# A change to a kernel

A Trainium2 kernel in Tile. Each change is traced through the code before it is run; then its result is given, and at the end why.

## The inputs

From the reference program:

~~~python
D_MODEL = 1024
BATCH = 1
SEQ = 2048
DEPTH = 1
HEAD_DIM = 64
ATT_WIDTH = D_MODEL // 2
N_ATT_HEADS = ATT_WIDTH // HEAD_DIM
DIL_PATTERNS = ((128, 1), (512, 4), (2048, 16))
POOL_WIDTH = D_MODEL - ATT_WIDTH
POOL_WINDOWS = (2, 4, 8, 16)
N_POOL_GROUPS = len(POOL_WINDOWS)
POOL_GROUP_DIM = POOL_WIDTH // N_POOL_GROUPS
IN_WIDTH = 3 * ATT_WIDTH + POOL_WIDTH
MIX_WIDTH = ATT_WIDTH + POOL_WIDTH
D_FF = ((8 * D_MODEL // 3 + 127) // 128) * 128
CONV_WIDTH = 3
PLE_DIM = 256
EPS = 1e-6
kernel_name = "hybrid_dilated_attn_multiscale_pool_block"
_drawn_inputs = setup_inputs
def setup_inputs(seed: int = 0) -> dict:
    key = jax.random.key(seed)
    ks = jax.random.split(key, 20)
    f32 = jnp.float32
    def nrm(k, shape, scale):
        return jax.random.normal(k, shape, f32) * scale
    return {
        "x": nrm(ks[0], (BATCH, SEQ, D_MODEL), 1.0),
        "p": nrm(ks[1], (DEPTH, BATCH, SEQ, PLE_DIM), 1.0),
        "ln_mix": 1.0 + nrm(ks[2], (DEPTH, D_MODEL), 0.02),
        "w_in": nrm(ks[3], (DEPTH, D_MODEL, IN_WIDTH), D_MODEL ** -0.5),
        "pool_w": nrm(ks[4], (DEPTH, N_POOL_GROUPS, POOL_GROUP_DIM, POOL_GROUP_DIM), POOL_GROUP_DIM ** -0.5),
        "pool_scale": 1.0 + nrm(ks[5], (DEPTH, POOL_WIDTH), 0.1),
        "w_out": nrm(ks[6], (DEPTH, MIX_WIDTH, D_MODEL), MIX_WIDTH ** -0.5),
        "ln_ffn": 1.0 + nrm(ks[7], (DEPTH, D_MODEL), 0.02),
        "w_up": nrm(ks[8], (DEPTH, D_MODEL, 2 * D_FF), D_MODEL ** -0.5),
        "conv_w": nrm(ks[9], (DEPTH, CONV_WIDTH, 2 * D_FF), CONV_WIDTH ** -0.5),
        "conv_b": nrm(ks[10], (DEPTH, 2 * D_FF), 0.02),
        "w_down": nrm(ks[11], (DEPTH, D_FF, D_MODEL), D_FF ** -0.5),
        "ln_ple": 1.0 + nrm(ks[12], (DEPTH, D_MODEL), 0.02),
        "w_ple_gate": nrm(ks[13], (DEPTH, D_MODEL, D_MODEL), D_MODEL ** -0.5),
        "w_ple": nrm(ks[14], (DEPTH, PLE_DIM, D_MODEL), PLE_DIM ** -0.5),
        "ln_final": 1.0 + nrm(ks[15], (D_MODEL,), 0.02),
    }
def setup_inputs(seed=0):
    import zlib
    import numpy as np
    out = dict(_drawn_inputs(seed))
    spreads = {}
    factors = {'ln_mix': 4.524, 'ln_ffn': 4.694, 'conv_b': 4.798, 'ln_ple': 8.0, 'ln_final': 2.861}
    for name, (base, spread) in spreads.items():
        noise = np.random.default_rng([zlib.crc32(name.encode()), seed]).standard_normal(out[name].shape)
        drawn = base * np.exp(spread * noise) if base else spread * noise
        out[name] = __import__('jax').numpy.asarray(drawn.astype(out[name].dtype))
    for name, factor in factors.items():
        out[name] = (out[name] * factor).astype(out[name].dtype)
    return out
~~~

## The kernel

This version passes the check below. Parts that the changes do not touch are left out, as marked.

~~~python
import math
from contextlib import ExitStack
import concourse.bass as bass
import concourse.tile as tile
from concourse import mybir
from concourse.masks import make_identity
from concourse._compat import with_exitstack
F32 = mybir.dt.float32
F32R = mybir.dt.float32r
AF = mybir.ActivationFunctionType
ALU = mybir.AluOpType
PSUM = bass.MemoryType.PSUM
DRAM = bass.MemoryType.DRAM
P = 128
D = 1024
KD = D // P
S = 2048
H = 8
DH = 64
NPAIR = H // 2
FF = 2816
NF = FF // P
CH = 512
NCH = S // CH
NQ = S // P
PLE = 256
KP = PLE // P
EPS = 1e-6
BIG = 3.0e38
QSCALE = -(DH ** -0.5)
WINDOWS = (2, 4, 8, 16)
V_MIX, V_FFN, V_PLE, V_FIN = 0, 8, 16, 24
V_PS = 32
V_CW = 36
V_CB = V_CW + 3 * 2 * NF
V_N = V_CB + 2 * NF
CFG = {"tt": 2, "ee": 2, 'ord': [['B', 0], ['M', 0], ['N', 0], ['S', 1], ['o', 7], ['F', 0], ['h', 2], ['nm', 0], ['fm', 0], ['l', 2], ['T', 1], ['V', 6], ['W', 6], ['ne', 0], ['fe', 0]], 'perm': [3, 2, 1, 0], 'fp': [[0], [1], [2], [3]], 'np': [[0, -1], [1], [2], [3]], 'm': [9, 10, 13, 4, 6, 7]}
class Shared:
    pass
def fp(ap):
    return ap.bitcast(F32)
def rdma(nc, dst, src):
    nc.sync.dma_start(fp(dst) if dst.dtype == F32R else dst, fp(src) if src.dtype == F32R else src)
class Ticker:
    def __init__(self):
        self.todo = []
    def later(self, n, fn):
        self.todo.append([n, fn])
    def tick(self):
        due = []
        for e in self.todo:
            e[0] -= 1
            if e[0] <= 0:
                due.append(e)
        for e in due:
            self.todo.remove(e)
            e[1]()
    def flush(self):
        while self.todo:
            self.tick()
def split(nc, hi, lo, src, low=None):
    nc.scalar.copy(hi, src)
    (low or nc.gpsimd).tensor_tensor(lo, src, fp(hi), op=ALU.subtract)
def mm3(nc, ps, wh, wl, ah, al, first, last):
    nc.tensor.matmul(ps, wh, ah, start=first, stop=False)
    nc.tensor.matmul(ps, wh, al, start=False, stop=False)
    nc.tensor.matmul(ps, wl, ah, start=False, stop=last)
def rms_scale(nc, g, st, acc, n=CH):
    nj = n // P
    accs = acc if isinstance(acc, list) else [acc]
    for j in range(nj):
        for i, a in enumerate(accs):
            nc.tensor.matmul(
                st[:, j : j + 1], a[:, j * P : (j + 1) * P], g.ones, start=i == 0, stop=i == len(accs) - 1
            )
    return inv_root(nc, g, st, nj)
def inv_root(nc, g, st, nj):
    ms = g.tiny.tile([P, 4], F32, tag="ms", bufs=2, name="ms")
    nc.scalar.activation(ms[:, :nj], st[:, :nj], AF.Identity, bias=g.eps, scale=1.0 / D)
    pw = g.tiny.tile([P, 4], F32, tag="pw", bufs=8, name="pw")
    nc.gpsimd.tensor_tensor(pw[:, :nj], ms[:, :nj], g.mhalf[:, :nj], op=ALU.pow)
    return pw
def spread_prep(nc, g, pool, pw, n=CH):
    nj = n // P
    ph = g.tiny.tile([P, 4], F32R, tag="ph", bufs=2, name="ph")
    pl = g.tiny.tile([P, 4], F32, tag="pl", bufs=2, name="pl")
# ... lines 87 to 89 left out
    for part in (fp(ph), pl):
# ... lines 91 to 99 left out
def spread(nc, pool, g, bc, dgs, n=CH):
    nj = n // P
    for i, dg in enumerate(dgs):
        nc.tensor.matmul(bc[:, :n], g.onesr, dg[:, :nj].rearrange("p a b -> p (a b)"), start=i == 0, stop=i == 1)
    if pool is None:
        return bc
    inv = pool.tile([P, CH], F32, tag="inv", bufs=1, name="inv")
    nc.scalar.copy(inv[:, :n], bc[:, :n])
    return inv
def add_square(nc, pool, acc, src, first, nsq=1, tile=None, eng=None):
    n = src.shape[-1]
    if first:
        nc.scalar.activation(acc[:, :n], src, AF.Square)
    else:
        sq = fp(tile("sq")) if tile else pool.tile([P, CH], F32, tag="sq", bufs=nsq, name="sq")
        if eng:
            eng.tensor_tensor(sq[:, :n], src, src, op=ALU.mult)
        else:
            nc.scalar.activation(sq[:, :n], src, AF.Square)
        nc.vector.tensor_tensor(acc[:, :n], acc[:, :n], sq[:, :n], op=ALU.add)
def normed(nc, g, hi, lo, src, inv, col, eng=None):
    gain = g.vec[:, col : col + 1]
    (eng or nc.vector).tensor_tensor(src, src, inv, op=ALU.mult)
    nc.scalar.activation(hi, src, AF.Copy, scale=gain)
    nc.vector.scalar_tensor_tensor(lo, src, gain, fp(hi), op0=ALU.mult, op1=ALU.subtract)
ACFG = dict(nk=3, sc=5, ml=[[1,3,5,11],[1,3,5,7]], pq=[], ph=[1,2,4,8], fi=1, mn=[1,2],ld=4, lu=2, la=3, a0=1, low=[[[1, 0], [1, 1], [1, 1], [0, 0]], [[0, 0]] * 4, [[0, 0]] * 4], man=("PE", "ACT", "DVE", "POOL"))
EN = dict(PE=mybir.EngineType.PE, ACT=mybir.EngineType.Activation, DVE=mybir.EngineType.DVE, POOL=mybir.EngineType.Pool)
def phase_project(tc, g, xT, w_in, pool_w, rcnt):
    nc = tc.nc
    tk = g.ticker
    NZ, NV = 6, 3
    chunks = [(0, 256), (256, 256)] + [(t, CH) for t in range(CH, S, CH)]
    with ExitStack() as ctx:
        wres = ctx.enter_context(tc.tile_pool(name="a_w", bufs=1, reuse_waits="tile"))
        sb = ctx.enter_context(tc.tile_pool(name="a_sb", bufs=1, reuse_waits="tile"))
        psum = ctx.enter_context(tc.tile_pool(name="a_ps", bufs=6, space=PSUM, reuse_waits="tile"))
        psum1 = ctx.enter_context(tc.tile_pool(name="a_ps1", bufs=1, space=PSUM, reuse_waits="tile"))
        def small(name):
            return sb.tile([P, CH], F32, tag="raw", bufs=3, name=name)
        def zt(name):
            return sb.tile([P, CH], F32R, tag="z", bufs=NZ, name=name)
        def zpair(name, n):
            a = zt(name + "h")
            if 2 * n <= CH:
                return a[:, :n], a[:, n : 2 * n]
            return a[:, :n], zt(name + "l")[:, :n]
        g.f32r_tile = lambda pool: pool.tile([P, CH], F32R, tag="z", bufs=NZ, name="dg")
        def fetch(c, grp, k):
            i = (grp * KD + k) % 3 if c == 0 and grp < 3 else 0
            tag, bufs = (("raw", 3), ("wuh", 3), ("wul", 3))[i]
            raw = sb.tile([P, 512], F32R if i else F32, tag=tag, bufs=bufs, name=f"wr{grp}_{k}")
            raw = fp(raw) if i else raw
            nc.sync.dma_start(raw, w_in[k * P : (k + 1) * P, grp * 512 : (grp + 1) * 512])
            return raw
        def load_w(pool, raw, grp, k, tag, bufs, low=None):
            hi = pool.tile([P, 512], F32R, tag=tag + "h", bufs=bufs, name=f"wh{grp}_{k}")
            lo = pool.tile([P, 512], F32R, tag=tag + "l", bufs=bufs, name=f"wl{grp}_{k}")
            split(nc, hi, lo, raw, low)
            return hi, lo
        pw_h = sb.tile([P, 4, P], F32R, tag="pwh", name="pw_h")
        pw_l = sb.tile([P, 4, P], F32R, tag="pwl", name="pw_l")
        rc = sb.tile([P, 4, 16], F32, tag="rc", name="rc")
        tails = [sb.tile([P, 15], F32, tag=f"tail{q}", name=f"tail{q}") for q in range(4)]
        held = {}
        def loads(c):
# ... lines 165 to 167 left out
            st.acc = sb.tile([P, CH], F32, tag="acc", name="acc")
            for hf in range(2):
                xt = sb.tile([P, 4, CH], F32, tag="x", bufs=2, name=f"x{c}_{hf}")
# ... lines 171 to 178 left out
        def square(st, k):
            eng = nc.gpsimd if st is first and k % 2 else None
            add_square(nc, sb, st.acc, st.xs[k][:, : st.n], k == 0, 1, zt if st is first else None, eng)
        def scale(st):
            st.pw = rms_scale(nc, g, psum1.tile([P, CH], F32, tag="st", name="st"), st.acc, st.n)
            st.dgs = spread_prep(nc, g, sb, st.pw, st.n)
        def spread_(st):
            st.inv = spread(nc, None, g, psum1.tile([P, CH], F32, tag="st", name="bc"), st.dgs, st.n)[:, : st.n]
        def norm_a(st, k):
            xk = st.xs[k][:, : st.n]
            nc.vector.tensor_tensor(xk, xk, st.inv[:, : st.n], op=ALU.mult)
        def norm_b(st, k):
            hi = sb.tile([P, CH], F32R, tag="hnh", bufs=KD, name=f"hnh{k}")
            lo = sb.tile([P, CH], F32R, tag="hnl", bufs=KD, name=f"hnl{k}")
            n = st.n
            st.hn.append((hi[:, :n], lo[:, :n]))
            gain = g.vec[:, V_MIX + k : V_MIX + k + 1]
            nc.scalar.activation(hi[:, :n], st.xs[k][:, :n], AF.Copy, scale=gain)
            st.low = lambda: nc.vector.scalar_tensor_tensor(
                lo[:, :n], st.xs[k][:, :n], gain, fp(hi[:, :n]), op0=ALU.mult, op1=ALU.subtract
            )
# ... lines 200 to 203 left out
        def fetch_to(i):
            while fetched[0] < len(wants) and wants[fetched[0]][0] <= i:
                _, c, grp, k = wants[fetched[0]]
                raws[c, grp, k] = fetch(c, grp, k)
                fetched[0] += 1
# ... lines 209 to 229 left out
        for c, (t0, n) in enumerate(chunks):
# ... lines 231 to 233 left out
            for gi, grp in enumerate((0, 1, 2, 3) if not final else (0, 1, 3, 2)):
# ... lines 235 to 238 left out
                ps = [psum.tile([P, CH], F32, tag="b1", name=f"z{c}_{grp}_{j}") for j in range(nt)]
# ... lines 240 to 285 left out
                def by_inv():
                    if unscaled:
                        pu = ps[unscaled.pop(0)][:, :n]
                        nc.vector.tensor_tensor(pu, pu, inv, op=ALU.mult)
                by_inv()
                for j in range(nt):
# ... lines 292 to 313 left out
                    elif grp == 2:
                        vt = sb.tile([P, H, 2, DH], F32R, tag="vt", bufs=NV, name="vt")
# ... lines 316 to 333 left out
def by_residue(t):
    return t.rearrange("p (r j) -> p r j", r=4)
def residues(t, t0, n):
    c, j0 = t0 // CH, t0 % CH // 4
    return t[:, c, :, j0 : j0 + n // 4]
def pool_branch(nc, g, sb, psum, c, q, ps, t0, n, tail, rc, pw_h, pw_l, zpair, final):
    HALO = 15
    w = WINDOWS[q]
    cs = slice(t0, t0 + n)
    u = sb.tile([P, HALO + CH], F32, tag="u", bufs=3, name="u")
# ... lines 344 to 350 left out
    def means():
        cur, first, have, i = u, 0, 1, 0
        while have < w:
            nxt = sb.tile([P, HALO + CH], F32, tag=("sa", "sb")[i % 2], name="ws")
# ... lines 355 to 370 left out
        def rest():
            nc.vector.tensor_tensor(dlo, dl, fp(dh), op=ALU.subtract)
            g.ticker.later(1 if final else ACFG["fi"], lambda: finish(dh, dlo))
# ... lines 374 to 377 left out
    def finish(dh, dlo):
        py = psum.tile([P, CH], F32, tag="py", name="py")[:, :n]
        mm3(nc, py, pw_h[:, q, :], pw_l[:, q, :], dh, dlo, True, True)
        sc = g.vec[:, V_PS + q : V_PS + q + 1]
        hi, lo = zpair("m", n)
        def emit():
            nc.scalar.activation(hi, py, AF.Copy, scale=sc)
            nc.vector.scalar_tensor_tensor(lo, py, sc, fp(hi), op0=ALU.mult, op1=ALU.subtract)
            nc.gpsimd.dma_start(fp(g.mh[4 + q][:, cs]), fp(hi))
            nc.gpsimd.dma_start(fp(g.ml[4 + q][:, cs]), fp(lo))
        g.ticker.later(1, emit)
    g.ticker.later(ACFG["ml"][1 if final else 0][q], means)
def tokens(t, n):
    return t[:, n // 4, :, 32 * (n % 4) : 32 * (n % 4) + 32]
def two_tiles(t, n):
    c, m = divmod(n, 4)
    if m:
        return t[:, c, :, 32 * m - 32 : 32 * m + 32].rearrange("p r (b j) -> p b r j", b=2)
    flat = t.rearrange("p c r j -> p (c r j)")
    a = (c - 1) * CH + 96
    return flat[:, a : a + 2 * 416].rearrange("p (b s j) -> p b s j", b=2, j=32)[:, :, 0:13:4, :]
def phase_attention(tc, g, mx, near_b, far_b):
    nc = tc.nc
    NS = H * NQ
    with ExitStack() as ctx:
        sb = ctx.enter_context(tc.tile_pool(name="b_sb", bufs=1, reuse_waits="tile"))
        ps_n = ctx.enter_context(tc.tile_pool(name="b_n", bufs=1, space=PSUM, reuse_waits="tile"))
        ps_f = ctx.enter_context(tc.tile_pool(name="b_f", bufs=2, space=PSUM, reuse_waits="tile"))
        ps_t = ctx.enter_context(tc.tile_pool(name="b_t", bufs=2, space=PSUM, reuse_waits="tile"))
        ps_o = ctx.enter_context(tc.tile_pool(name="b_o", bufs=1, space=PSUM, reuse_waits="tile"))
        heads, steps, groups, pairs = {}, {}, {}, {}
        def load_qk(h):
# ... lines 410 to 412 left out
            t.qhh = sb.tile([P, S], F32R, tag="qhh", bufs=2, name=f"qhh{h}")
            t.qll = sb.tile([P, S], F32R, tag="qll", bufs=2, name=f"qll{h}")
            t.qr = t.qhh.rearrange("p (c r) -> p r c", r=4)
            t.qlr = t.qll.rearrange("p (c r) -> p r c", r=4)
            t.ks = sb.tile([P, NCH, 4, P], F32R, tag="ks", bufs=2, name=f"ks{h}")
            t.nb = sb.tile([P, 256], F32, tag="nb", bufs=2, name=f"nb{h}")
            t.fb = sb.tile([P, 512], F32, tag="fb", bufs=2, name=f"fb{h}")
# ... lines 420 to 427 left out
        def load_v(h):
# ... lines 429 to 433 left out
            for q in range(4):
                v1 = sb.tile([P, 4, P], F32R, tag="v1", bufs=7, name=f"v1_{h}_{q}")
                v3 = sb.tile([P, 4, P], F32R, tag="v3", bufs=6, name=f"v3_{h}_{q}")
# ... lines 437 to 441 left out
        def begin(s):
            h, n = divmod(s, NQ)
            if s % (2 * NQ) == 0:
                pt = pairs[h // 2] = Shared()
                pt.st1 = mx.tile([P, 2, 2, NQ], F32, tag="st1", bufs=2, name="st1")
                pt.st3 = mx.tile([P, 4, 2, 2, 4], F32, tag="st3", bufs=2, name="st3")
                pt.s1 = mx.tile([P, S], F32, tag="s1", bufs=2, name="s1")
                pt.s3 = mx.tile([P, 4, CH], F32, tag="s3", bufs=2, name="s3")
            st = steps[s] = Shared()
            st.n = n = n - n % 4 + CFG["perm"][n % 4]
            st.t, st.pt, st.e = heads[h], pairs[h // 2], h % 2
            st.r, st.i = divmod(n, 4)
            st.nb, st.nf = min(n, 1) + 1, st.i + 1
            st.wn, st.wf = st.nb * P, st.nf * P
            st.ns, st.fs = slice(256 - st.wn, 256), slice(256, 256 + st.wf)
            st.nm1, st.nm3 = st.pt.st1[:, 0, st.e, n : n + 1], st.pt.st3[:, st.r, 0, st.e, st.i : st.i + 1]
            st.d1, st.d3 = st.pt.st1[:, 1, st.e, n : n + 1], st.pt.st3[:, st.r, 1, st.e, st.i : st.i + 1]
            st.tt = sb.tile([P, 768], F32, tag="tt", bufs=CFG["tt"], name="tt")
            st.ee = sb.tile([P, 768], F32, tag="ee", bufs=CFG["ee"], name="ee")
        def far_scores(s):
            st = steps[s]
            t = st.t
            st.fv = ps_f.tile([P, CH], F32, tag="f", name="sf")[:, : st.wf]
            keys = t.ks[:, : st.nf, st.r, :]
            cl = slice(st.i * P, (st.i + 1) * P)
            nc.tensor.matmul(st.fv, t.qr[:, st.r, cl], keys, start=True, stop=False)
            nc.tensor.matmul(st.fv, t.qlr[:, st.r, cl], keys, start=False, stop=True)
        def near_scores(s):
            st = steps[s]
            t, n = st.t, st.n
            if s == 0:
                near_bank.append(ps_n.tile([P, CH], F32, tag="n", name="sn"))
            st.nv = near_bank[0][:, (s % 2) * 256 : (s % 2) * 256 + st.wn]
            keys = tokens(t.ks, n) if st.nb == 1 else two_tiles(t.ks, n)
            qs = slice(n * P, (n + 1) * P)
            nc.tensor.matmul(st.nv, t.qhh[:, qs], keys, start=True, stop=False, skip_group_check=True)
            nc.tensor.matmul(st.nv, t.qll[:, qs], keys, start=False, stop=True, skip_group_check=True)
        def near_max(s):
            st = steps[s]
            nc.vector.tensor_tensor_reduce(
                st.tt[:, st.ns], st.nv, st.t.nb[:, 256 - st.wn :], 1.0, BIG, ALU.add, ALU.min, st.nm1
            )
        def far_max(s):
            st = steps[s]
            nc.vector.tensor_tensor_reduce(
                st.tt[:, st.fs], st.fv, st.t.fb[:, 512 - st.wf :], 1.0, BIG, ALU.add, ALU.min, st.nm3
            )
        def near_exp(s):
            st = steps[s]
            nc.scalar.activation(st.ee[:, st.ns], st.tt[:, st.ns], AF.Exp, bias=st.nm1, scale=-1.0, accum_out=st.d1)
        def far_exp(s):
            st = steps[s]
            nc.scalar.activation(st.ee[:, st.fs], st.tt[:, st.fs], AF.Exp, bias=st.nm3, scale=-1.0, accum_out=st.d3)
        def turn(s):
            st = steps[s]
            st.tp = ps_t.tile([P, 1024], F32, tag="t", name="tp")
            for b in range(2 - st.nb, 2 + st.nf):
                bs = slice(b * P, (b + 1) * P)
                nc.tensor.transpose(st.tp[:, bs], st.ee[:, bs], g.ident)
        def high(s):
            if s % 4 == 0:
                gr = groups[s // 4] = Shared()
                gr.h = sb.tile([P, 24, P], F32R, tag="pth", bufs=2, name="pth")
                gr.l = sb.tile([P, 24, P], F32R, tag="ptl", bufs=2, name="ptl")
            gr, st = groups[s // 4], steps[s]
            a, z = 2 - st.nb, 2 + st.nf
            b0 = 6 * st.i
            st.src = st.tp[:, a * P : z * P]
            st.dh = gr.h[:, b0 + a : b0 + z, :].rearrange("p a b -> p (a b)")
            st.dl = gr.l[:, b0 + a : b0 + z, :].rearrange("p a b -> p (a b)")
            nc.scalar.copy(st.dh, st.src)
        def low(s):
            st = steps.pop(s)
            nc.vector.tensor_tensor(st.dl, st.src, fp(st.dh), op=ALU.subtract)
        def near_pv(gi, kbs, first):
            gr, t, q0 = groups[gi], heads[gi // 4], 4 * (gi % 4)
            for kb in kbs:
                if q0 + kb < 0:
                    continue
                m0, m1 = max(0, kb), min(3, kb + 1)
                b0, b1 = 6 * m0 + kb - m0 + 1, 6 * m1 + kb - m1 + 1
                kt = q0 + kb
                for pt in (gr.h, gr.l):
                    nc.tensor.matmul(
                        gr.o[:, m0 * P : (m1 + 1) * P],
                        t.v1[kt // 4][:, kt % 4, :],
                        pt[:, b0 : b1 + 1 : 5, :],
# ... lines 529 to 533 left out
        def far_pv(gi, kbs, first):
            gr, t = groups[gi], heads[gi // 4]
            for kb in kbs:
                for pt in (gr.h, gr.l):
                    nc.tensor.matmul(
                        gr.o[:, kb * P :],
                        t.v3[gi % 4][:, kb, :],
                        pt[:, 6 * kb + 2 + kb : 21 + kb : 6, :],
                        start=first,
# ... lines 543 to 546 left out
        def halves_sum(dst, o, e):
            mine = slice(DH * e, DH * e + DH)
            other = slice(DH * (1 - e), DH * (1 - e) + DH)
            ev = sb.tile([P, CH], F32, tag="ev", bufs=2, name="ev")
            nc.scalar.copy(ev[mine], o[other])
            nc.vector.tensor_tensor(dst, o[mine], ev[mine], op=ALU.add)
        def values(v):
            gi, part = v // 4, v % 4
            gr = groups[gi]
            if part % 2 == 0:
                gr.o = ps_o.tile([P, CH], F32, tag="o", name="o")
            if part < 2:
                far_pv(gi, CFG["fp"][2 * part], part == 0)
            else:
                near_pv(gi, CFG["np"][2 * part - 4], part == 2)
        def values_b(v):
            gi, part = v // 4, v % 4
            if part < 2:
                far_pv(gi, CFG["fp"][2 * part + 1], False)
            else:
                near_pv(gi, CFG["np"][2 * part - 3], False)
        def fold(v):
# ... lines 569 to 574 left out
            mine = slice(DH * e, DH * e + DH)
            if part == 1:
                halves_sum(pt.s3[mine, q, :], gr.o, e)
            else:
                halves_sum(pt.s1[mine, q * CH : (q + 1) * CH], gr.o, e)
                groups.pop(gi)
        def stats(s):
            if (s + 1) % (2 * NQ) == 0:
                pr = s // (2 * NQ)
                mix_stats(nc, g, mx, ps_t, pr, pairs[pr])
        def mix(s):
            for pr in range(NPAIR - 1):
                d = s - (pr + 1) * 2 * NQ
                if d == CFG["m"][0]:
                    mix_lift(nc, g, mx, pairs[pr])
                if d == CFG["m"][1]:
                    mix_weights(nc, g, mx, pr, pairs[pr])
                for c in range(NCH):
                    if d == CFG["m"][2] + CFG["m"][3] * c:
                        mix_fetch(nc, g, mx, nc.gpsimd, pr, pairs[pr], c)
                    if d == CFG["m"][2] + CFG["m"][3] * c + CFG["m"][4]:
                        mix_products(nc, g, mx, nc.gpsimd, pairs[pr], c)
                    if d == CFG["m"][2] + CFG["m"][3] * c + CFG["m"][5]:
                        mix_store(nc, g, mx, nc.gpsimd, nc.gpsimd, pr, pairs[pr], c)
        near_bank = []
        with tc.manual_schedule(engines=set(EN.values())):
# ... lines 601 to 620 left out
def mix_stats(nc, g, sb, psum, pr, pt):
    tp = psum.tile([P, 1024], F32, tag="t", name="tps")
    nc.tensor.transpose(tp[:64, :P], pt.st1.rearrange("p a e n -> p (a e n)"), g.ident)
    far = tp[:16, CH:].rearrange("p (c r) -> p r c", r=4)
    for r in range(4):
        nc.tensor.transpose(far[:, r, :], pt.st3[:, r].rearrange("p a e i -> p (a e i)"), g.ident)
    sx = sb.tile([64, P], F32, tag="sx", name="sx")
    nc.vector.tensor_copy(sx, tp[:64, :P])
    sy = sb.tile([16, CH], F32, tag="sy", name="sy")
    nc.vector.tensor_copy(sy, tp[:16, CH:])
    q = nc.gpsimd
    q.dma_start(g.std[pr], sx)
    q.dma_start(g.stf[pr], sy)
    pt.sn = sb.tile([P, 2, 2, 16], F32, tag="sn", name="sn")
    pt.sf = sb.tile([P, 2, 2, 16], F32, tag="sf", name="sf")
    q.dma_start(
        pt.sn.rearrange("p a e r -> p (a e) r"),
        g.std[pr].rearrange("(ae n) q -> ae (n q)", n=NQ).rearrange("ae (i r) -> i ae r", r=16),
    )
    q.dma_start(
        pt.sf.rearrange("p a e r -> p (a e) r"),
        g.stf[pr].rearrange("(ae n) q -> ae (n q)", n=4).rearrange("ae (i r) -> i ae r", r=16),
    )
def mix_lift(nc, g, sb, pt):
    sn, st3 = pt.sn, pt.sf
    lo = sb.tile([P, 2, 16], F32, tag="lo", name="lo")
    nc.vector.tensor_tensor(lo, sn[:, 0], st3[:, 0], op=ALU.min)
    pt.wts = sb.tile([P, 2, 2, 16], F32, tag="wts", name="wts")
    ex = sb.tile([P, 2, 2, 16], F32, tag="ex", name="ex")
    nc.vector.tensor_tensor(ex[:, 0], lo, sn[:, 0], op=ALU.subtract)
    nc.vector.tensor_tensor(ex[:, 1], lo, st3[:, 0], op=ALU.subtract)
    nc.scalar.activation(pt.wts, ex, AF.Exp)
def mix_weights(nc, g, sb, pr, pt):
    sn, st3, wts = pt.sn, pt.sf, pt.wts
    dn = sb.tile([P, 2, 2, 16], F32, tag="dn", name="dn")
    nc.vector.tensor_tensor(dn[:, 0], wts[:, 0], sn[:, 1], op=ALU.mult)
    nc.vector.tensor_tensor(dn[:, 1], wts[:, 1], st3[:, 1], op=ALU.mult)
    nc.vector.tensor_tensor(dn[:, 0], dn[:, 0], dn[:, 1], op=ALU.add)
    rs = sb.tile([P, 2, 16], F32, tag="rs", name="rs")
    nc.vector.reciprocal(rs, dn[:, 0])
    nc.vector.tensor_tensor(wts, wts, rs[:, None, :, :].to_broadcast([P, 2, 2, 16]), op=ALU.mult)
    nc.gpsimd.dma_start(
        g.wd[pr].rearrange("ae (i r) -> i ae r", r=16), wts.rearrange("p a e r -> p (a e) r")
    )
def mix_fetch(nc, g, sb, q, pr, pt, c, bufs=NCH):
    cs = slice(c * CH, (c + 1) * CH)
    wb = []
    for a in range(2):
        w = sb.tile([P, CH], F32, tag=f"wb{a}", bufs=bufs, name=f"wb{a}")
        q.dma_start(w, g.wd[pr][2 * a : 2 * a + 2, None, cs].to_broadcast([2, DH, CH]))
        wb.append(w)
    pt.__dict__.setdefault("wb", {})[c] = wb
def mix_products(nc, g, sb, eng, pt, c):
    cs = slice(c * CH, (c + 1) * CH)
    wb = pt.wb.pop(c)
    m1 = sb.tile([P, CH], F32, tag="m1", bufs=1, name="m1")
    m3 = sb.tile([P, CH], F32, tag="m3", bufs=1, name="m3")
    eng.tensor_tensor(m1, pt.s1[:, cs], wb[0], op=ALU.mult)
    eng.tensor_tensor(
        m3.rearrange("p (i r) -> p i r", r=4),
        pt.s3.rearrange("p r i -> p i r")[:, c * P : c * P + P, :],
        wb[1].rearrange("p (i r) -> p i r", r=4),
        op=ALU.mult,
    )
    eng.tensor_tensor(m1, m1, m3, op=ALU.add)
    pt.m1 = m1
def mix_split(nc, eng, pt, hi, lo):
    nc.vector.tensor_copy(hi, pt.m1)
    eng.tensor_tensor(lo, pt.m1, fp(hi), op=ALU.subtract)
def mix_store(nc, g, sb, eng, q, pr, pt, c):
    cs = slice(c * CH, (c + 1) * CH)
    hi = sb.tile([P, CH], F32R, tag="ah", bufs=1, name="ah")
    lo = sb.tile([P, CH], F32R, tag="al", bufs=1, name="al")
    mix_split(nc, eng, pt, hi, lo)
    q.dma_start(fp(g.mh[pr][:, cs]), fp(hi))
    q.dma_start(fp(g.ml[pr][:, cs]), fp(lo))
def phase_rest(tc, g, mxs, mx, last_pair, xT, pT, w_out, w_up, w_down, w_gate, w_ple, outT):
    nc = tc.nc
    tk = g.ticker
    NW = 5
    with ExitStack() as ctx:
        sb = ctx.enter_context(tc.tile_pool(name="c_sb", bufs=1, reuse_waits="tile"))
        ps2 = ctx.enter_context(tc.tile_pool(name="c_ps2", bufs=2, space=PSUM, reuse_waits="tile"))
        psum = ctx.enter_context(tc.tile_pool(name="c_ps1", bufs=4, space=PSUM, reuse_waits="tile"))
        def bank(name):
            return psum.tile([P, CH], F32, tag="b1", name=name)
        def bank2(name):
            return ps2.tile([P, 1024], F32, tag="b2", name=name)
        def load_w(src, name, low=None):
            raw = sb.tile([P, 1024], F32, tag="raw", bufs=2, name="r" + name)
            nc.sync.dma_start(raw, src)
            hi = sb.tile([P, 1024], F32R, tag="wh", bufs=NW, name="h" + name)
            lo = sb.tile([P, 1024], F32R, tag="wl", bufs=NW, name="l" + name)
            split(nc, hi, lo, raw, low)
            return hi, lo
        def load_w2(pool, src, name, low=None):
            raw = sb.tile([P, 1024], F32, tag="raw", bufs=2, name="r" + name)
            nc.sync.dma_start(raw, src)
            hi = pool.tile([P, 1024], F32R, tag="xh", bufs=3, name="h" + name)
            lo = pool.tile([P, 1024], F32R, tag="xl", bufs=3, name="l" + name)
            split(nc, hi, lo, raw, low)
            return hi, lo
        g.f32r_tile = lambda pool: pool.tile([P, CH], F32R, tag="dg", bufs=2, name="dg")
        def new_acc():
            return sb.tile([P, CH], F32, tag="acc", bufs=2, name="acc")
        hn2 = {}
        stat = [bank2]
        rows = lambda w, k: w[k * P : (k + 1) * P, :]
        cctx = ExitStack()
        cb = cctx.enter_context(tc.tile_pool(name="c_c", bufs=1, reuse_waits="tile"))
        ks = [4, 5, 6, 7, 0, 1, 2, 3]
        wo = {}
        with tc.manual_schedule(engines={mybir.EngineType.DVE, mybir.EngineType.Activation}):
            for i, k in enumerate(ks):
                if i == 4:
                    mix_lift(nc, g, mx, last_pair)
                    mix_weights(nc, g, mx, NPAIR - 1, last_pair)
                    for cc in range(NCH):
                        mix_fetch(nc, g, mx, nc.scalar, NPAIR - 1, last_pair, cc)
                low = nc.vector
                wo[k] = load_w(rows(w_out, k), f"wo{k}", low) if i < NW else load_w2(cb, rows(w_out, k), f"wo{k}", low)
        hnp = None
        def hn_tiles(c, k):
            hi = hnp.tile([P, CH], F32R, tag="hnh", bufs=16, name=f"hnh{c}_{k}")
            lo = hnp.tile([P, CH], F32R, tag="hnl", bufs=16, name=f"hnl{c}_{k}")
            return hi, lo
        def mix_tiles(c, k):
            mh = cb.tile([P, CH], F32R, tag="mh", bufs=8, name=f"mh{c}_{k}")
            ml = cb.tile([P, CH], F32R, tag="ml", bufs=8, name=f"ml{c}_{k}")
            return mh, ml
        def load_mix(c, k):
            cs = slice(c * CH, (c + 1) * CH)
            mh, ml = mix_tiles(c, k)
            rdma(nc, mh, g.mh[k][:, cs])
            rdma(nc, ml, g.ml[k][:, cs])
            return mh, ml
        def out_norm(c, acc, hs):
            def one():
                g.pw[c] = rms_scale(nc, g, stat[0]("st"), acc)
                if c < 2:
                    dgs = spread_prep(nc, g, sb, g.pw[c])
                    tk.later(2, lambda: two(dgs))
            def two(dgs):
                inv = spread(nc, sb, g, bank2("bc"), dgs)
                for k in range(KD):
                    hn2[c, k] = hn_tiles(c, k)
                    normed(nc, g, *hn2[c, k], hs[k], inv, V_FFN + k)
            tk.later(4, one)
        for c in range(NCH):
# ... lines 770 to 774 left out
            pss = []
            def part(grp, kk):
                for k in kk:
                    for j in range(4):
                        js = slice((4 * grp + j) * P, (4 * grp + j + 1) * P)
                        mm3(nc, pss[grp][j], wo[k][0][:, js], wo[k][1][:, js], *mix[k], k == ks[0], k == ks[-1])
                    tk.tick()
            def begin(grp):
                if grp == 0:
                    pss.append([bank(f"o{c}_{j}") for j in range(4)])
                else:
                    two = [bank2(f"o{c}_{4 + 2 * j}") for j in range(2)]
                    pss.append([two[j // 2][:, (j % 2) * CH : (j % 2 + 1) * CH] for j in range(4)])
                for j in range(4):
                    x = cb.tile([P, CH], F32, tag="xh1", bufs=10, name=f"xc{c}")
                    nc.sync.dma_start(x, xT[4 * grp + j, :, cs])
                    xs.append(x)
            def end(grp):
                for j in range(4):
                    jj = 4 * grp + j
                    nc.vector.tensor_tensor(xs[jj], pss[grp][j], xs[jj], op=ALU.add)
                    nc.scalar.dma_start(g.h1[jj][:, cs], xs[jj])
                    add_square(nc, sb, acc, xs[jj], jj == 0)
                    hs.append(xs[jj])
            if c == 0:
                for grp in range(2):
                    begin(grp)
                    part(grp, ks[:7])
                for cc in range(NCH):
                    mix_products(nc, g, mx, nc.vector, last_pair, cc)
                    if cc == 0:
                        mix[ks[7]] = mix_tiles(c, ks[7])
                        mix_split(nc, nc.vector, last_pair, *mix[ks[7]])
                    else:
                        mix_store(nc, g, mx, nc.vector, nc.scalar, NPAIR - 1, last_pair, cc)
                mxs.close()
                hnp = ctx.enter_context(tc.tile_pool(name="c_hn", bufs=1, side="right", reuse_waits="tile"))
                for grp in range(2):
                    part(grp, ks[7:])
                    end(grp)
            else:
                for grp in range(2):
                    begin(grp)
                    part(grp, ks)
                    end(grp)
# ... lines 820 to 823 left out
        fb = fctx.enter_context(tc.tile_pool(name="c_f", bufs=1, reuse_waits="tile"))
# ... lines 825 to 834 left out
        def ahead(n):
            while nload[0] < min(n, len(order)):
                kind, half, i = key = order[nload[0]]
                src = {"u": lambda: w_up[i], "d": lambda: rows(w_down, i), "g": lambda: rows(w_gate, i)}[kind]()
                units[key] = load_w(src, f"{kind}{half}_{i}")
                nload[0] += 1
        used = [0]
        def unit(*key):
            used[0] += 1
            ahead(used[0] + 2)
            return units.pop(key)
        halo, late, between = [], [], []
        def conv(dst, ps, f, half):
            if not halo:
                hl = fb.tile([P, 192], F32, tag="halo", name="halo")
# ... lines 850 to 852 left out
            W = 1024
# ... lines 854 to 862 left out
        def up(f, half, first):
# ... lines 864 to 867 left out
            for w, c in turns:
# ... lines 869 to 878 left out
                if c == 1:
                    y = fb.tile([P, 1024], F32, tag="y", bufs=3, name="y")
# ... lines 881 to 884 left out
            ah = fb.tile([P, 1024], F32R, tag="ah", bufs=4, name="ah")
            al = fb.tile([P, 1024], F32R, tag="al", bufs=4, name="al")
            split(nc, ah, al, ys[0])
            return ah, al
        def down(fs, acts, hs, half, done=None):
            wd = [unit("d", half, f) for f in fs]
            for c in range(2):
# ... lines 892 to 904 left out
        def renorm(dgs, src, cs, key, col, n=CH):
            inv = spread(nc, sb, g, bank("bc"), dgs, n)
            def one(k):
                hn2[key, k] = hn_tiles(key, k)
                tmp = fb.tile([P, CH], F32, tag="nt", bufs=2, name="nt")
                nc.scalar.dma_start(tmp, src[k][:, cs])
                normed(nc, g, *hn2[key, k], tmp, inv, col + k, nc.gpsimd)
            between.extend(lambda k=k: one(k) for k in range(KD))
        def chunk(c):
            return slice(c * CH, (c + 1) * CH)
        hss = [[[], []], [[], []]]
        def load_h(half, c, j):
            ht = fb.tile([P, CH], F32, tag="h", bufs=16, name=f"h{half}_{c}_{j}")
            nc.sync.dma_start(ht, g.h1[j][:, chunk(2 * half + c)])
            hss[half][c].append(ht)
        for half in range(2):
# ... lines 921 to 950 left out
            def square(c, j, half=half, accs=accs, hs=hs):
                add_square(
                    nc, sb, accs[c], hs[c][j], j == 0, 1, lambda name: fb.tile([P, CH], F32, tag="nt", bufs=2, name=name)
                )
                if j == KD - 1:
                    def fin(row=4 + 2 * half + c, acc=accs[c]):
                        g.pw[row] = rms_scale(nc, g, stat[0]("st"), acc)
                    tk.later(3, fin)
            def done(c, j, half=half, hs=hs, square=square):
                nc.scalar.dma_start(g.h2[j][:, chunk(2 * half + c)], hs[c][j])
                if half == 0:
                    late.append(lambda: (square(c, j), load_h(1, c, j)))
                else:
                    square(c, j)
# ... lines 965 to 967 left out
        db = ctx.enter_context(tc.tile_pool(name="c_d", bufs=1, reuse_waits="tile"))
# ... lines 969 to 972 left out
        for k in range(KP):
            raw = sb.tile([P, 1024], F32, tag="raw", bufs=2, name="rwp")
            nc.sync.dma_start(raw, rows(w_ple, k))
            hi = db.tile([P, 1024], F32R, tag="wph", bufs=2, name="wph")
            lo = db.tile([P, 1024], F32R, tag="wpl", bufs=2, name="wpl")
            split(nc, hi, lo, raw, nc.vector if k % 2 else None)
            wp.append((hi, lo))
        HF = CH // 2
        pieces = [(c * CH, CH, 0, 4 + c) for c in range(3)] + [(3 * CH, HF, 0, 7), (3 * CH + HF, HF, HF, 7)]
        def norm3(i):
            t0, n, off, row = pieces[i]
            n = CH
            dgs = spread_prep(nc, g, sb, g.pw[row])
            def rest():
                inv = spread(nc, sb, g, bank2("bc"), dgs)
                for k in range(KD):
                    hn2[row, k] = hn_tiles(row, k)
                    tmp = db.tile([P, CH], F32, tag="nt", bufs=3, name="nt")
                    nc.sync.dma_start(tmp, g.h2[k][:, t0 : t0 + n])
                    normed(nc, g, *hn2[row, k], tmp, inv, V_PLE + k)
            tk.later(2, rest)
        for i, (t0, n, off, row) in enumerate(pieces):
            cs = slice(t0, t0 + n)
            pp = []
            for k in range(KP):
                raw = db.tile([P, CH], F32, tag="nt", bufs=3, name="praw")[:, :n]
                nc.sync.dma_start(raw, pT[k, :, cs])
                hi = db.tile([P, CH], F32R, tag="pph", bufs=2, name="pph")[:, :n]
                lo = db.tile([P, CH], F32R, tag="ppl", bufs=2, name="ppl")[:, :n]
# ... lines 1002 to 1006 left out
            def gate(k, j, gp):
                js = slice(j * P, (j + 1) * P)
                hn = [a[:, off : off + n] for a in hn2[row, k]]
                mm3(nc, gp, wg[k][0][:, js], wg[k][1][:, js], *hn, k == 0, k == KD - 1)
            def embed(j, pl):
                js = slice(j * P, (j + 1) * P)
                for k in range(KP):
                    mm3(nc, pl, wp[k][0][:, js], wp[k][1][:, js], *pp[k], k == 0, k == KP - 1)
            def close(j, gp, pl):
                o = j * n % CH
                if o == 0:
                    whole.append(db.tile([P, CH], F32, tag="h3", bufs=11, name="h3"))
                ht = whole[-1][:, o : o + n]
                nc.sync.dma_start(ht, g.h2[j][:, cs])
                hs.append(ht)
                sg = db.tile([P, CH], F32, tag="sg", bufs=2, name="sg")[:, :n]
                nc.scalar.activation(sg, gp, AF.Sigmoid)
                nc.vector.tensor_tensor(sg, sg, pl, op=ALU.mult)
                nc.vector.tensor_tensor(ht, ht, sg, op=ALU.add)
                if last and j == KD - 1:
                    sq = db.tile([P, CH], F32, tag="nt", bufs=3, name="sq")[:, :n]
                    nc.scalar.activation(sq, ht, AF.Square)
                    sqs.append(sq)
                else:
                    add_square(nc, sb, acc, ht, j == 0)
# ... lines 1032 to 1058 left out
            def one(n=n, acc=acc, hs=hs, cs=cs, sqs=sqs, whole=whole):
                dgs = spread_prep(nc, g, sb, rms_scale(nc, g, bank2("st"), [acc] + sqs, n), n)
                tk.later(1, lambda: two_(n, dgs, hs, cs, whole))
# ... lines 1062 to 1064 left out
                def scaled(j):
                    gain = g.vec[:, V_FIN + j : V_FIN + j + 1]
                    nc.vector.scalar_tensor_tensor(hs[j], hs[j], gain, inv, op0=ALU.mult, op1=ALU.mult)
                    if j % m == m - 1:
                        nc.scalar.dma_start(
                            outT[j - m + 1 : j + 1, :, cs].rearrange("j p t -> p j t"),
                            whole[j // m].rearrange("p (j t) -> p j t", j=m),
                        )
# ... lines 1073 to 1077 left out
def tile_layer(ctx, tc, xT, pT, vec, w_in, pool_w, w_out, w_up, w_down, w_gate, w_ple, near_b, far_b, rcnt, outT, upto=9):
    nc = tc.nc
    g = Shared()
    cst = ctx.enter_context(tc.tile_pool(name="cst", bufs=1))
    dr = ctx.enter_context(tc.tile_pool(name="dr", bufs=1, space=DRAM))
    g.ident = cst.tile([P, P], F32, tag="ident", name="ident")
    make_identity(nc, g.ident)
    g.onesr = cst.tile([P, P], F32R, tag="onesr", name="onesr")
    g.ones = cst.tile([P, 16], F32, tag="ones", name="ones")[:, :1]
    nc.gpsimd.memset(g.ones, 1.0)
    nc.vector.tensor_copy(g.onesr, g.ones.to_broadcast([P, P]))
    g.tiny = ctx.enter_context(tc.tile_pool(name="tiny", bufs=1))
    g.pw = {}
    g.mhalf = cst.tile([P, 4], F32, tag="mhalf", name="mhalf")
    nc.gpsimd.memset(g.mhalf, -0.5)
    right = ctx.enter_context(tc.tile_pool(name="right", bufs=1, side="right"))
    g.eps = right.tile([P, 56], F32, tag="eps", name="eps")[:, :1]
    nc.gpsimd.memset(g.eps, EPS)
    g.vec = cst.tile([P, V_N], F32, tag="vec", name="vec")
    nc.scalar.dma_start(g.vec, vec)
    def per(n, shape, dt, name):
        return [dr.tile(shape, dt, tag=f"{name}{i}", name=f"{name}{i}") for i in range(n)]
# ... lines 1100 to 1103 left out
    g.vn = dr.tile([NQ, 4, P // 4, H, 2, DH], F32R, tag="vn", name="vn")
    g.vf = dr.tile([4, NQ, P // 4, H, 2, DH], F32R, tag="vf", name="vf")
# ... lines 1106 to 1113 left out
    with tc.manual_schedule(engines={mybir.EngineType.PE}):
        with tc.manual_schedule(engines={EN[e] for e in ACFG["man"]}):
            phase_project(tc, g, xT, w_in, pool_w, rcnt)
        if upto > 1:
            mxs = ExitStack()
            mx = mxs.enter_context(tc.tile_pool(name="b_mx", bufs=1, side="right", reuse_waits="tile"))
# ... lines 1120 to 1125 left out
_INS = ["xT", "pT", "vec", "w_in", "pool_w", "w_out", "w_up", "w_down", "w_gate", "w_ple", "near_b", "far_b", "rcnt"]
# ... lines 1127 to 1130 left out
    def cols(a):
        return c(np.asarray(a).reshape(-1, P).T)
    by_r = np.arange(P).reshape(P // 4, 4).T.ravel()
    near = np.full((H, P, 256), BIG, f)
    far = np.full((H, P, 512), BIG, f)
# ... lines 1136 to 1142 left out
        near[h] = np.where((dn >= 0) & (dn <= P), sl * dn, BIG).astype(f)[:, np.r_[by_r, P + by_r]]
        b = 4 * sl * df - np.where(two & three, math.log(2.0), 0.0)
        far[h] = np.where(two | three, b, BIG).astype(f)
# ... lines 1146 to 1166 left out
def kernel(**inputs):
# ... lines 1168 to 1173 left out
    for name in _INS:
        a = laid[name]
        arrays[f"in_{name}_dram"] = a
        args.append(nc.dram_tensor(f"in_{name}_dram", a.shape, mybir.dt.from_np(a.dtype), kind="ExternalInput").ap())
    out = nc.dram_tensor("out_0_dram", (KD, P, S), F32, kind="ExternalOutput").ap()
# ... lines 1179 to 1183 left out
~~~

## The check

Each version is built for the chip and then run in the instruction-level simulator with its race detector on. The run must end, and the outputs must be finite and agree with the reference within bounds. A version can fail by a data race, a semaphore race, a deadlock, NaN or inf, wrong values, a read of memory that it has not written, or a refusal by the build. The simulator fills memory that was never written with NaN and refuses most reads of bytes that still belong to an earlier tile. Tile gives a tile its slot at its first write; tiles of one tag take their slots in the order in which the code first writes them, while other ready work may be reordered; a deadlock over slots is found when the kernel is built.

## Change 1, to the kernel above

~~~diff
--- before.py
+++ after.py
@@ -501,11 +501,11 @@
         def high(s):
             if s % 4 == 0:
                 gr = groups[s // 4] = Shared()
-                gr.h = sb.tile([P, 24, P], F32R, tag="pth", bufs=2, name="pth")
-                gr.l = sb.tile([P, 24, P], F32R, tag="ptl", bufs=2, name="ptl")
+                gr.h = sb.tile([P, 21, P], F32R, tag="pth", bufs=2, name="pth")
+                gr.l = sb.tile([P, 21, P], F32R, tag="ptl", bufs=2, name="ptl")
             gr, st = groups[s // 4], steps[s]
             a, z = 2 - st.nb, 2 + st.nf
-            b0 = 6 * st.i
+            b0 = 5 * st.i
             st.src = st.tp[:, a * P : z * P]
             st.dh = gr.h[:, b0 + a : b0 + z, :].rearrange("p a b -> p (a b)")
             st.dl = gr.l[:, b0 + a : b0 + z, :].rearrange("p a b -> p (a b)")
@@ -519,13 +519,13 @@
                 if q0 + kb < 0:
                     continue
                 m0, m1 = max(0, kb), min(3, kb + 1)
-                b0, b1 = 6 * m0 + kb - m0 + 1, 6 * m1 + kb - m1 + 1
+                b0, b1 = 4 * m0 + kb + 1, 4 * m1 + kb + 1
                 kt = q0 + kb
                 for pt in (gr.h, gr.l):
                     nc.tensor.matmul(
                         gr.o[:, m0 * P : (m1 + 1) * P],
                         t.v1[kt // 4][:, kt % 4, :],
-                        pt[:, b0 : b1 + 1 : 5, :],
+                        pt[:, b0 : b1 + 1 : 4, :],
                         start=first,
                         stop=False,
                         skip_group_check=True,
@@ -538,7 +538,7 @@
                     nc.tensor.matmul(
                         gr.o[:, kb * P :],
                         t.v3[gi % 4][:, kb, :],
-                        pt[:, 6 * kb + 2 + kb : 21 + kb : 6, :],
+                        pt[:, 6 * kb + 2 : 18 + kb : 5, :],
                         start=first,
                         stop=False,
                         skip_group_check=True,
@@ -581,8 +581,12 @@
         def stats(s):
             if (s + 1) % (2 * NQ) == 0:
                 pr = s // (2 * NQ)
-                mix_stats(nc, g, mx, ps_t, pr, pairs[pr])
+                (mix_stats if pr < NPAIR - 1 else last_stats)(nc, g, mx, ps_t, pr, pairs[pr])
         def mix(s):
+            if s == NS + 1:
+                last_lift(nc, g, mx, pairs[NPAIR - 1])
+            if s == NS + 2:
+                last_weights(nc, g, mx, pairs[NPAIR - 1])
             for pr in range(NPAIR - 1):
                 d = s - (pr + 1) * 2 * NQ
                 if d == CFG["m"][0]:
@@ -641,6 +645,49 @@
         pt.sf.rearrange("p a e r -> p (a e) r"),
         g.stf[pr].rearrange("(ae n) q -> ae (n q)", n=4).rearrange("ae (i r) -> i ae r", r=16),
     )
+def last_stats(nc, g, sb, psum, pr, pt):
+    sel = sb.tile([8, NCH, 2, DH], F32R, tag="sel", name="sel")
+    for c in range(NCH):
+        nc.vector.tensor_copy(sel[:, c], g.ident[:8, c : 8 : NCH, None].to_broadcast([8, 2, DH]))
+    pt.sel = sel
+    pt.nf = sb.tile([8, 2, 2, CH], F32, tag="nf", name="nf")
+    near, far = (psum.tile([P, 1024], F32, tag="t", name=f"tp{x}") for x in "nf")
+    for a in range(2):
+        for m in range(4):
+            nc.tensor.transpose(
+                near[:8, a * CH + m * P : a * CH + (m + 1) * P],
+                pt.st1[:, a].rearrange("p e (i m) -> p m e i", m=4)[:, m],
+                g.ident,
+            )
+        out = far[:8, a * CH : (a + 1) * CH].rearrange("p (j r) -> p r j", r=4)
+        for r in range(4):
+            nc.tensor.transpose(out[:, r, :], pt.st3[:, r, a].rearrange("p e i -> p (e i)"), g.ident)
+    nc.vector.tensor_copy(pt.nf[:, 0].rearrange("p a t -> p (a t)"), near[:8])
+    nc.scalar.copy(pt.nf[:, 1].rearrange("p a t -> p (a t)"), far[:8])
+def last_lift(nc, g, sb, pt):
+    nf = pt.nf
+    lo = pt.lo = sb.tile([P, CH], F32, tag="m1", bufs=1, name="lo")[:8]
+    nc.vector.tensor_tensor(lo, nf[:, 0, 0], nf[:, 1, 0], op=ALU.min)
+    nc.vector.tensor_tensor(nf[:, :, 0], lo[:, None, :].to_broadcast([8, 2, CH]), nf[:, :, 0], op=ALU.subtract)
+    nc.scalar.activation(nf[:, :, 0], nf[:, :, 0], AF.Exp)
+def last_weights(nc, g, sb, pt):
+    nf, lo = pt.nf, pt.lo
+    nc.vector.tensor_tensor(nf[:, :, 1], nf[:, :, 0], nf[:, :, 1], op=ALU.mult)
+    nc.vector.tensor_tensor(lo, nf[:, 0, 1], nf[:, 1, 1], op=ALU.add)
+    nc.vector.reciprocal(lo, lo)
+    nc.vector.tensor_tensor(nf[:, :, 0], nf[:, :, 0], lo[:, None, :].to_broadcast([8, 2, CH]), op=ALU.mult)
+    pt.w = []
+    for x in range(2):
+        hi, low = (sb.tile([P, CH], F32R, tag=f"wb{y}", bufs=2, name=f"w{y}")[:8] for y in range(2))
+        nc.scalar.copy(hi, nf[:, x, 0])
+        nc.vector.tensor_tensor(low, nf[:, x, 0], fp(hi), op=ALU.subtract)
+        pt.w.append((hi, low))
+def last_fetch(nc, ps, pt, c):
+    sel = pt.sel[:, c].rearrange("p e d -> p (e d)")
+    for x in range(2):
+        for i, w in enumerate(pt.w[x]):
+            nc.tensor.matmul(ps[:, x * CH : (x + 1) * CH], sel, w, start=i == 0, stop=i == 1)
+    pt.__dict__.setdefault("wb", {})[c] = [ps[:, x * CH : (x + 1) * CH] for x in range(2)]
 def mix_lift(nc, g, sb, pt):
     sn, st3 = pt.sn, pt.sf
     lo = sb.tile([P, 2, 16], F32, tag="lo", name="lo")
@@ -662,7 +709,7 @@
     nc.gpsimd.dma_start(
         g.wd[pr].rearrange("ae (i r) -> i ae r", r=16), wts.rearrange("p a e r -> p (a e) r")
     )
-def mix_fetch(nc, g, sb, q, pr, pt, c, bufs=NCH):
+def mix_fetch(nc, g, sb, q, pr, pt, c, bufs=2):
     cs = slice(c * CH, (c + 1) * CH)
     wb = []
     for a in range(2):
@@ -689,8 +736,8 @@
     eng.tensor_tensor(lo, pt.m1, fp(hi), op=ALU.subtract)
 def mix_store(nc, g, sb, eng, q, pr, pt, c):
     cs = slice(c * CH, (c + 1) * CH)
-    hi = sb.tile([P, CH], F32R, tag="ah", bufs=1, name="ah")
-    lo = sb.tile([P, CH], F32R, tag="al", bufs=1, name="al")
+    hi = sb.tile([P, CH], F32R, tag="ah", bufs=2, name="ah")
+    lo = sb.tile([P, CH], F32R, tag="al", bufs=2, name="al")
     mix_split(nc, eng, pt, hi, lo)
     q.dma_start(fp(g.mh[pr][:, cs]), fp(hi))
     q.dma_start(fp(g.ml[pr][:, cs]), fp(lo))
@@ -730,15 +777,12 @@
         cb = cctx.enter_context(tc.tile_pool(name="c_c", bufs=1, reuse_waits="tile"))
         ks = [4, 5, 6, 7, 0, 1, 2, 3]
         wo = {}
-        with tc.manual_schedule(engines={mybir.EngineType.DVE, mybir.EngineType.Activation}):
-            for i, k in enumerate(ks):
-                if i == 4:
-                    mix_lift(nc, g, mx, last_pair)
-                    mix_weights(nc, g, mx, NPAIR - 1, last_pair)
-                    for cc in range(NCH):
-                        mix_fetch(nc, g, mx, nc.scalar, NPAIR - 1, last_pair, cc)
-                low = nc.vector
-                wo[k] = load_w(rows(w_out, k), f"wo{k}", low) if i < NW else load_w2(cb, rows(w_out, k), f"wo{k}", low)
+        def load_wo(k):
+            name = f"wo{k}"
+            if k in ks[:NW]:
+                wo[k] = load_w(rows(w_out, k), name, nc.vector)
+            else:
+                wo[k] = load_w2(cb, rows(w_out, k), name, nc.vector)
         hnp = None
         def hn_tiles(c, k):
             hi = hnp.tile([P, CH], F32R, tag="hnh", bufs=16, name=f"hnh{c}_{k}")
@@ -797,16 +841,35 @@
                     add_square(nc, sb, acc, xs[jj], jj == 0)
                     hs.append(xs[jj])
             if c == 0:
-                for grp in range(2):
-                    begin(grp)
-                    part(grp, ks[:7])
-                for cc in range(NCH):
-                    mix_products(nc, g, mx, nc.vector, last_pair, cc)
-                    if cc == 0:
-                        mix[ks[7]] = mix_tiles(c, ks[7])
-                        mix_split(nc, nc.vector, last_pair, *mix[ks[7]])
-                    else:
-                        mix_store(nc, g, mx, nc.vector, nc.scalar, NPAIR - 1, last_pair, cc)
+                with tc.manual_schedule(engines={EN["DVE"], EN["ACT"]}):
+                    def mixed(cc):
+                        mix_products(nc, g, mx, nc.vector, last_pair, cc)
+                        if cc == 0:
+                            mix[ks[7]] = mix_tiles(c, ks[7])
+                            mix_split(nc, nc.vector, last_pair, *mix[ks[7]])
+                        else:
+                            mix_store(nc, g, mx, nc.vector, nc.scalar, NPAIR - 1, last_pair, cc)
+                    load_wo(ks[0])
+                    for cc in range(2):
+                        last_fetch(nc, bank2("wb"), last_pair, cc)
+                    begin(0)
+                    mixed(0)
+                    load_wo(ks[1])
+                    part(0, ks[:1])
+                    last_fetch(nc, bank2("wb"), last_pair, 2)
+                    mixed(1)
+                    load_wo(ks[2])
+                    part(0, ks[1:2])
+                    mixed(2)
+                    last_fetch(nc, bank2("wb"), last_pair, 3)
+                    load_wo(ks[3])
+                    part(0, ks[2:3])
+                    mixed(3)
+                    for k in ks[4:]:
+                        load_wo(k)
+                    part(0, ks[3:7])
+                    begin(1)
+                    part(1, ks[:7])
                 mxs.close()
                 hnp = ctx.enter_context(tc.tile_pool(name="c_hn", bufs=1, side="right", reuse_waits="tile"))
                 for grp in range(2):
~~~

### Trace

1. The diff, hunk by hunk.
 - `high`: `pth`/`ptl` go from 24 to 21 blocks, and `b0` from `6 * st.i` to `5 * st.i`.
 - `near_pv`, `far_pv`: block indices and steps follow the new packing.
 - `stats`, `mix`: the last pair takes `last_stats`, then `last_lift` at `NS + 1` and `last_weights` at `NS + 2`.
 - New helpers: tags `sel`, `nf`, two `t` tiles in `ps_t`, `m1` reused for `lo`, `wb0`/`wb1` reused for split weights, and matmuls into PSUM.
 - `mix_fetch` goes to `bufs=2`; `ah`/`al` in `mix_store` go to `bufs=2`.
 - `phase_rest`: the preload loop becomes `load_wo`, and chunk 0 is interleaved with `last_fetch` and `mixed` under a manual DVE/ACT order.

2. Packing. Step i writes blocks `5i + a` to `5i + i + 2`: i=0 reaches 2, i=1 writes 5..8, i=2 writes 10..14, i=3 writes 15..20. Twenty-one blocks suffice and none overlap.
 - Near: key kb for query m sits at 5m + (kb − m) + 1 = 4m + kb + 1. For kb=0 the slice `1:6:4` gives 1 and 5; for kb=2 it gives 11 and 15; for kb=3 it gives 16; for kb=−1 it gives 0.
 - Far: 5i + 2 + kb starts at 6kb + 2 and ends at 17 + kb, with step 5. For kb=3 that is block 20 alone.
 - The indices match the writes.

3. Space in attention, in bytes per partition. `pth`/`ptl` shrink by 3·512·2·2 = 6144. In `mx`, `sel` adds 2048, `nf` 8192 and `ah`/`al` 4096, while `wb0`/`wb1` lose 8192: net +6144. The two changes cancel exactly, so the attention total equals that of the passing code.

4. Space in `phase_rest`, where `b_sb` is gone and `mx` is 6144 larger.
 - `c_sb`: 8192 + 20480 + 20480 + 4096 + 4096 + 2048 + 2048 = 61440.
 - `c_c`: 24576 + 32768 + 20480 = 77824.
 - `mx`: 1024 for `st1`/`st3`, 32768 for `s1`/`s3`, 2560 for `sx`/`sy`, 512 for `sn`/`sf`, 1024 for the small mix tiles, 8192 `wb`, 4096 `m1`/`m3`, 8192 `ah`/`al`, 2048 `sel`, 8192 `nf` = 68608.
 - `cst`, `tiny` and `right`: about 2656. The printed total is 210528.
 - The Trainium skill's SBUF page puts the usable size near 208 KiB, which is 212992. About 2464 bytes remain over the printed tags.

5. `wb` with two slots. `CFG["m"]` puts fetches at d = 13, 17, 21, 25 and products at d = 19, 23, 27, 31. Chunks 0 and 1 are live at 17; chunk 0 is consumed at 19, before the fetch at 21; chunk 1 at 23, before the fetch at 25. Two slots hold. Pair 2's last product is at s = 127 and its store at s = 128, so `lo` on `m1` at 129 and the four weight tiles at 130 find their slots released.

6. Values of the last pair. `st1` for fixed m has columns (e, i) with n = 4i + m, so its transpose gives row 4e + i and column 128m + q, which is the token within chunk i. `st3` for residue r lands at column 4j + r through `(j r)`. `sel[p, c, e]` is one where p = 4e + c, so the matmul gives head e its chunk c. `exp(lo - nf)`, the weighted denominators and the reciprocal repeat the old formula. The 3-D stationary view of `st1` has one uniform step of 4 elements; how the builder takes it is unseen.

7. PSUM slots in `last_stats`. `ps_t` has `bufs=2`, and eight banks are already in use: 1 for `n`, 2 for `f`, 4 for `t`, 1 for `o`. The old `mix_stats` took one `t` tile. The new line `near, far = (psum.tile([P, 1024], F32, tag="t", ...) ...)` takes two. Question: are both slots free when these tiles are first written?

8. The order comes from `CFG["ord"]`: `M 0, N 0, S 1, o 7, F 0, h 2, ..., l 2, T 1, ...`. The driver lines are left out, but the fifteen entries match the fifteen stage functions, and the second numbers read as step lags. The old code had to call `mix` at s = 128 for pair 2's last store, which agrees with that reading. By iteration:
 - 127: `high(125)`, `low(125)`, then `turn(126)`, which writes `tp` of step 126.
 - 128: `stats(127)`, then `high(126)`, `low(126)`, then `turn(127)`.
 At `stats(127)`, step 125's slot has its readers already issued, while step 126's slot still awaits `nc.scalar.copy(st.dh, st.src)` and the DVE subtraction in `low(126)`.

9. Slots by hand. `near` takes the slot of step 125. `far`, written second, needs the slot of step 126. That slot is released only after `high(126)` on ACT and `low(126)` on DVE.
 - ACT in program order: `nc.scalar.copy(pt.nf[:, 1]..., far[:8])` from `last_stats`, later `high(126)`.
 - PE in program order: near and far transposes interleaved by `a`. The first far transpose waits for step 126's slot.
 The ACT copy needs the far transposes; those need the slot; the slot needs `high(126)`, which stands behind the ACT copy. `near` also stays open, since its second half follows the stuck far transposes.

10. Can reordering break the cycle? `with tc.manual_schedule(engines=set(EN.values()))` covers PE, ACT, DVE and POOL, so `high(126)` is not moved ahead of the far copy. On DVE the near copy likewise precedes `low(126)`. If the labels S and T were exchanged, `tp` of step 127 would be live instead, with `high(127)` one iteration later, and the same cycle would stand. In the passing code the single tile took the free slot, which is why pairs 0 to 2 still run.

11. Remaining places. In `phase_rest`, `bank2` has two slots. Fetches 0 and 1 fill them; `mixed(0)` precedes fetch 2 and `mixed(1)` precedes fetch 3; `begin(1)` follows `mixed(3)`. That ring turns. Each DVE product reads one PSUM operand (`wb`) and one from SBUF, as the PSUM page allows. `load_wo(ks[0])` to `load_wo(ks[3])` each precede the `part` that reads them, and `ks[4:]` are loaded before `part(0, ks[3:7])`. The removed preload block took the old `mix_lift`, `mix_weights` and `mix_fetch` for the last pair, and `pt.wb` now comes from `last_fetch`.

12. Weighing. Indices, values, printed space and the later PSUM ring close. The two-tile request at `stats(127)` meets an unread transpose tile and, with ACT held in program order, makes a cycle on every schedule allowed. It should appear as a slot deadlock when the kernel is built, before any value is computed. The remaining doubt is the unprinted driver loop, should it place the last `stats` call elsewhere than `ord` says.

Verdict before the run: it deadlocks (chance of passing: 9 in 100).

### Result

The version deadlocked.

~~~text
DeadlockException: Deadlock detected!
Tile tpf_7408 (needed by I-7413, InstMatmult from kernel.py::664) is waiting for a slot of tag 't' of pool 'b_t' (bufs=2); all of that tag's slots are held by tp_7384, tpn_7407.
If the tiles on a line above must be live at the same time, raise bufs= for their tag or give some of them another tag.
  line 1242, in kernel: with tile.TileContext(nc) as tc:
~~~

## Trying a fix

Step 9 found this fault: `tpf_7408` is the `far` tile that the message leaves waiting for tag `t`, with `tp_7384` and `tpn_7407` holding both slots. The repair must close `near` before `far` is first written, because eight banks leave no room for `bufs=3`.

~~~diff
--- before.py
+++ after.py
@@ -652,5 +652,5 @@
     pt.sel = sel
     pt.nf = sb.tile([8, 2, 2, CH], F32, tag="nf", name="nf")
-    near, far = (psum.tile([P, 1024], F32, tag="t", name=f"tp{x}") for x in "nf")
+    near = psum.tile([P, 1024], F32, tag="t", name="tpn")
     for a in range(2):
         for m in range(4):
@@ -660,8 +660,10 @@
                 g.ident,
             )
+    nc.vector.tensor_copy(pt.nf[:, 0].rearrange("p a t -> p (a t)"), near[:8])
+    far = psum.tile([P, 1024], F32, tag="t", name="tpf")
+    for a in range(2):
         out = far[:8, a * CH : (a + 1) * CH].rearrange("p (j r) -> p r j", r=4)
         for r in range(4):
             nc.tensor.transpose(out[:, r, :], pt.st3[:, r, a].rearrange("p e i -> p (e i)"), g.ident)
-    nc.vector.tensor_copy(pt.nf[:, 0].rearrange("p a t -> p (a t)"), near[:8])
     nc.scalar.copy(pt.nf[:, 1].rearrange("p a t -> p (a t)"), far[:8])
 def last_lift(nc, g, sb, pt):
~~~

All eight near transposes and the DVE copy now precede the first far transpose, so `far` can take the slot that `near` gives up while step 126's tile stays live. The ACT copy then needs nothing from `high(126)`. No space is added. What remains is what the deadlock may have hidden: the 3-D view of `st1` in the transpose, the unprinted driver, the narrow SBUF total and the chunk 0 order, all of which look sound by count. Chance of passing: 80 in 100.

The patched version passed the check.

The pass bears out the cause and forecast: with `near` read out before the first far transpose, the slots suffice, for the check; nothing was run on a chip. The patch cures the fault: it changes which tiles are live together. It gives up interleaving the near and far transposes, so PE waits for the DVE copy between them. `last_stats` is the only printed place that opens two `t` tiles. The word "must" in the try is too strong: closing `near` first is one repair. By the order in `CFG["ord"]`, calling `stats` after `low(126)` and before `turn(127)` would break the same cycle; that was not run, and the driver loop is left out. Hunks of the change were not tested singly.

## Why change 1 failed

The deciding rule, from the message and the code, is that tiles live together need a slot each, and a slot whose release stands behind its own waiter never comes free. Before the change, `mix_stats` asked for a single `t` tile, so its transposes and copies never waited for the slot of the step still to be read by `high` and `low`; the same engine order was then harmless.

On a chip. The build stops while the instructions are being ordered, so no program exists and nothing reaches a chip.

The trace in hindsight. Steps 7 to 10 decided it, and step 9 gave the cycle. Step 8 rested on the left-out driver loop, read from `CFG["ord"]`; the message supports that reading without saying which step `tp_7384` belongs to. The doubt of step 6 over the 3-D view of `st1` is settled by the pass, as are, as far as the check goes, the packing, space, selector and later PSUM ring of steps 2 to 6 and 11, which the patched version keeps together with the iterations of `last_lift` and `last_weights`.

To carry over. When a helper in a software-pipelined loop under a manual engine order needs more tiles of a shared tag live at once than before, count which earlier tiles of that tag still have readers issued after the helper. The slots deadlock if a new tile can only take the slot of such an earlier tile and the release of that slot stands behind instructions that wait for the new tile. A release that stands behind the helper does no harm where another slot of the tag comes free in time, as `near`'s does in the patch.
